# A change to a kernel

A Trainium2 kernel in Tile. Each change is traced through the code before it is run; then its result is given, and at the end why.

## The inputs

From the reference program:

~~~python
D_MODEL = 1024
BATCH = 1
SEQ = 512
DEPTH = 2
GRID_W = 64
D_MIX = D_MODEL
N_ATT_HEADS = 8
HEAD_DIM = 64
D_ATT = N_ATT_HEADS * HEAD_DIM
D_LRU = D_MIX - D_ATT
N_LRU_BLOCKS = 8
LRU_BLOCK = D_LRU // N_LRU_BLOCKS
WIN_H_MAX = 8
WIN_W = 16
CONV_LRU = 4
LRU_PAD = (2, 1)
LRU_C = 8.0
D_FF = 3 * D_MODEL
CONV_FFN = 3
D_IN = 3 * D_ATT + 2 * D_LRU
EPS = 1e-6
kernel_name = "hymba_natten_rglru_convffn_encoder"
_drawn_inputs = setup_inputs
def setup_inputs(seed: int = 0) -> dict:
    key = jax.random.key(seed)
    ks = jax.random.split(key, 20)
    f32 = jnp.float32
    nrm = lambda k, shape, s: jax.random.normal(k, shape, f32) * s
    a_c = jax.random.uniform(ks[8], (DEPTH, 2, D_LRU), f32, 0.9, 0.999)
    a0 = a_c ** (1.0 / LRU_C)
    lru_lam = jnp.log(a0) - jnp.log1p(-a0)
    return {
        "x": nrm(ks[0], (BATCH, SEQ, D_MODEL), 1.0),
        "g_mix": 1.0 + nrm(ks[1], (DEPTH, D_MODEL), 0.02),
        "w_in": nrm(ks[2], (DEPTH, D_MODEL, D_IN), D_MODEL ** -0.5),
        "rel_bias": nrm(ks[3], (DEPTH, N_ATT_HEADS, 2 * WIN_H_MAX - 1, 2 * WIN_W - 1), 0.5),
        "conv_lru_w": nrm(ks[4], (DEPTH, CONV_LRU, D_LRU), CONV_LRU ** -0.5),
        "conv_lru_b": nrm(ks[5], (DEPTH, D_LRU), 0.01),
        "lru_w": nrm(ks[6], (DEPTH, 2, 2, N_LRU_BLOCKS, LRU_BLOCK, LRU_BLOCK), LRU_BLOCK ** -0.5),
        "lru_b": nrm(ks[7], (DEPTH, 2, 2, D_LRU), 0.1),
        "lru_lam": lru_lam,
        "g_att": 1.0 + nrm(ks[9], (DEPTH, D_ATT), 0.02),
        "g_rec": 1.0 + nrm(ks[10], (DEPTH, D_LRU), 0.02),
        "w_out": nrm(ks[11], (DEPTH, D_MIX, D_MODEL), (2.0 * D_MIX) ** -0.5),
        "g_ffn": 1.0 + nrm(ks[12], (DEPTH, D_MODEL), 0.02),
        "w_up": nrm(ks[13], (DEPTH, D_MODEL, 2 * D_FF), D_MODEL ** -0.5),
        "conv_ffn_w": nrm(ks[14], (DEPTH, CONV_FFN, D_FF), CONV_FFN ** -0.5),
        "conv_ffn_b": nrm(ks[15], (DEPTH, D_FF), 0.01),
        "w_down": nrm(ks[16], (DEPTH, D_FF, D_MODEL), (2.0 * D_FF) ** -0.5),
        "g_final": 1.0 + nrm(ks[17], (D_MODEL,), 0.02),
    }
def setup_inputs(seed=0):
    import zlib
    import numpy as np
    out = dict(_drawn_inputs(seed))
    spreads = {}
    factors = {'g_att': 4.346, 'g_rec': 4.649, 'g_ffn': 4.16, 'conv_ffn_b': 8.0, 'g_final': 2.866}
    for name, (base, spread) in spreads.items():
        noise = np.random.default_rng([zlib.crc32(name.encode()), seed]).standard_normal(out[name].shape)
        drawn = base * np.exp(spread * noise) if base else spread * noise
        out[name] = __import__('jax').numpy.asarray(drawn.astype(out[name].dtype))
    for name, factor in factors.items():
        out[name] = (out[name] * factor).astype(out[name].dtype)
    return out
~~~

## The kernel

This version passes the check below.

~~~python
import math
from contextlib import ExitStack
import concourse.bass as bass
import concourse.tile as tile
from concourse import mybir
from concourse.masks import make_identity
from concourse._compat import with_exitstack
F32 = mybir.dt.float32
F32R = mybir.dt.float32r
AF = mybir.ActivationFunctionType
ALU = mybir.AluOpType
P = 128
D = 1024
T = 512
L = 2
H = 8
GW = 64
ROWS = T // GW
ND = D // P
DFF = 3 * D
NJ = DFF // P
DA = 512
NA = DA // P
EPS = 1e-6
MASKED = -1e30
HALF = NJ // 2
BLOCKS = [(0, 24, 0), (8, 32, 192), (24, 32, 192), (40, 24, 448)]
NBIAS = 640
def weight_plan():
    plan = []
    for l in range(L):
        def pairs(w, k0, nk, ms):
            for k in range(k0, k0 + nk, 2):
                plan.append((w, l, [(k + a, m) for a in range(2) for m in ms]))
        def column(w, m):
            plan.append((w, l, [(k, m) for k in range(8)]))
        pairs("w_in", 0, 8, [12, 13, 14, 15])
        for i in range(4):
            column("w_in", i)
            column("w_in", 4 + i)
            if i < 2:
                plan.append(("gate", l, [(2 * i + a, dg) for a in range(2) for dg in range(4)]))
        for i in range(8, 12):
            column("w_in", i)
        for i in range(16, 20):
            column("w_in", i)
        pairs("w_out", 0, 8, [0, 1, 2, 3])
        for m in range(4, 8):
            column("w_out", m)
        for hf in range(2):
            j0 = hf * HALF
            for j in range(j0, j0 + HALF):
                if j == 0:
                    pairs("w_up", 0, 8, [0, NJ, 1, NJ + 1])
                elif j > 1:
                    column("w_up", j)
                    column("w_up", NJ + j)
            pairs("w_down", j0, HALF, [0, 1, 2, 3])
            seq = [(j0 + k, m) for m in range(4, 8) for k in range(HALF)]
            for i in range(0, len(seq), 8):
                plan.append(("w_down", l, seq[i:i + 8]))
    return plan
COLS = {}
NCOLS = 0
for _l in range(L):
    for _n, _k in (("g_mix", 8), ("g_att", 4), ("g_rec", 4), ("g_ffn", 8), ("conv_lru_w", 16),
                   ("conv_lru_b", 4), ("conv_ffn_w", 72), ("conv_ffn_b", 24)):
        COLS[_n, _l] = NCOLS
        NCOLS += _k
for _n, _k in (("lru_b", 32), ("lru_lam", 16), ("g_final", 8)):
    COLS[_n] = NCOLS
    NCOLS += _k
@with_exitstack
def encoder(ctx: ExitStack, tc: tile.TileContext, x_d, w_d, cols_d, bias_d, out_d):
    nc = tc.nc
    plan = weight_plan()
    def pool(name, bufs, space=None):
        kw = {"space": space} if space is not None else {}
        return ctx.enter_context(tc.tile_pool(name=name, bufs=bufs, **kw))
    const = pool("const", 1)
    p_x = pool("p_x", 1)
    p_xg = pool("p_xg", 16)
    p_h = pool("p_h", 24)
    p_fb = pool("p_fb", 4)
    p_w4 = pool("p_w4", 1)
    p_t = pool("p_t", 12)
    p_r = pool("p_r", 3)
    p_s = pool("p_s", 8)
    p_raw = pool("p_raw", 4)
    p_hi = pool("p_hi", 4)
    p_lo = pool("p_lo", 4)
    p_b = pool("p_b", 2)
    PS = bass.MemoryType.PSUM
    ps_mm = pool("ps_mm", 3, PS)
    ps_s = pool("ps_s", 2, PS)
    ps_pt = pool("ps_pt", 2, PS)
    ps_o = pool("ps_o", 1, PS)
    def big(pl, tag, name, dt=F32):
        return pl.tile([P, T], dt, tag=tag, name=name)
    def psum(pl, name):
        return pl.tile([P, T], F32, tag="ps", name=name)
    def group_banks(which, name):
        if which == 0:
            return [psum(pl, f"{name}{i}") for i, pl in enumerate((ps_s, ps_s, ps_pt, ps_pt))]
        return [psum(pl, f"{name}{i}") for i, pl in enumerate((ps_mm, ps_mm, ps_mm, ps_o))]
    def f32(ap):
        return ap.bitcast(F32)
    def urgent(i=1):
        return tc.high_priority(offset=150) if i else ExitStack()
    raws, halves = {}, {}
    state = {"load": 0, "split": 0, "use": 0}
    AHEAD_LOAD, AHEAD_SPLIT = 6, 3
    def load_to(n):
        while state["load"] < min(n, len(plan)):
            i = state["load"]
            raws[i] = p_raw.tile([P, 1024], F32, tag="raw", name=f"raw{i}")
            nc.sync.dma_start(raws[i], w_d[i])
            state["load"] += 1
    def split_to(n):
        while state["split"] < min(n, len(plan)):
            i = state["split"]
            load_to(i + 1)
            raw = raws.pop(i)
            hi = p_hi.tile([P, 1024], F32R, tag="hi", name=f"hi{i}")
            lo = p_lo.tile([P, 1024], F32R, tag="lo", name=f"lo{i}")
            with urgent(i):
                nc.scalar.activation(hi, raw, AF.Copy)
                nc.vector.tensor_tensor(out=lo, in0=raw, in1=f32(hi), op=ALU.subtract)
            halves[i] = (hi, lo)
            state["split"] += 1
    def chunk(w, l, first):
        i = state["use"]
        assert plan[i][0] == w and plan[i][1] == l and plan[i][2][0] == first, (plan[i], w, l, first)
        split_to(i + 1 + AHEAD_SPLIT)
        load_to(i + 1 + AHEAD_LOAD)
        state["use"] += 1
        return halves.pop(i)
    def blk(c, i):
        return c[0][:, i * P:(i + 1) * P], c[1][:, i * P:(i + 1) * P]
    def mm3(ps, a, b, start, stop):
        nc.tensor.matmul(ps, a[0], b[0], start=start, stop=False)
        nc.tensor.matmul(ps, a[0], b[1], start=False, stop=False)
        nc.tensor.matmul(ps, a[1], b[0], start=False, stop=stop)
    def gemm_group(banks, w, l, k0, nk, ms, rhs, before_last=None):
        for k in range(0, nk, 2):
            if k == nk - 2 and before_last:
                before_last()
            rs = [rhs(k + a) for a in range(2)]
            c = chunk(w, l, (k0 + k, ms[0]))
            for a in range(2):
                for i in range(4):
                    mm3(banks[i], blk(c, 4 * a + i), rs[a], k + a == 0, k + a == nk - 1)
    def gemm_column(ps, w, l, m, rhs):
        c = chunk(w, l, (0, m))
        for k in range(8):
            mm3(ps, blk(c, k), rhs[k], k == 0, k == 7)
    cols = const.tile([P, NCOLS], F32, name="cols")
    x = []
    for k in range(ND):
        x.append(p_x.tile([P, T], F32, tag=f"x{k}", name=f"x{k}"))
    nc.scalar.dma_start(cols, cols_d)
    for k in range(ND):
        nc.sync.dma_start(x[k], x_d[k])
        if k % 2 == 0:
            load_to(k // 2 + 1)
    def col(name, i, l=None):
        o = COLS[name if l is None else (name, l)] + i
        return cols[:, o:o + 1]
    ones = const.tile([P, P], F32, name="ones")
    nc.gpsimd.memset(ones, 1.0)
    eps = const.tile([P, 1], F32, name="eps")
    nc.gpsimd.memset(eps, EPS)
    expo = const.tile([P, 4], F32, name="expo")
    nc.gpsimd.memset(expo, -0.5)
    ident = const.tile([P, P], F32, name="ident")
    make_identity(nc, ident)
    NL = 16
    lam = cols[:, COLS["lru_lam"]:COLS["lru_lam"] + NL]
    sp = const.tile([P, NL], F32, name="sp")
    spn = const.tile([P, NL], F32, name="spn")
    half_b = const.tile([P, 32], F32, name="half_b")
    def prepare_decay():
        e = const.tile([P, NL], F32, name="sp_e")
        s = const.tile([P, NL], F32, name="sp_s")
        s2 = const.tile([P, NL], F32, name="sp_s2")
        q = const.tile([P, NL], F32, name="sp_q")
        y = const.tile([P, NL], F32, name="sp_y")
        nc.vector.tensor_scalar(out=y, in0=lam, scalar1=-1.0, scalar2=None, op0=ALU.mult)
        nc.vector.tensor_tensor(out=s, in0=y, in1=lam, op=ALU.max)
        nc.scalar.activation(e, s, AF.Exp, scale=-1.0)
        nc.vector.tensor_scalar(out=s2, in0=e, scalar1=2.0, scalar2=None, op0=ALU.add)
        nc.vector.reciprocal(q, s2)
        nc.vector.tensor_tensor(out=s, in0=e, in1=q, op=ALU.mult)
        nc.vector.tensor_tensor(out=s2, in0=s, in1=s, op=ALU.mult)
        nc.vector.tensor_scalar(out=q, in0=s2, scalar1=1.0 / 17, scalar2=1.0 / 15, op0=ALU.mult, op1=ALU.add)
        for n in (13, 11, 9, 7, 5, 3, 1):
            nc.vector.tensor_tensor(out=q, in0=q, in1=s2, op=ALU.mult)
            nc.vector.tensor_scalar(out=q, in0=q, scalar1=1.0 / n, scalar2=None, op0=ALU.add)
        nc.vector.scalar_tensor_tensor(out=s, in0=s, scalar=2.0, in1=q, op0=ALU.mult, op1=ALU.mult)
        nc.vector.scalar_tensor_tensor(out=s, in0=y, scalar=0.0, in1=s, op0=ALU.max, op1=ALU.add)
        nc.vector.tensor_scalar(out=sp, in0=s, scalar1=4.0, scalar2=None, op0=ALU.mult)
        nc.vector.tensor_scalar(out=spn, in0=s, scalar1=-4.0, scalar2=None, op0=ALU.mult)
        nc.vector.tensor_scalar(out=half_b, in0=cols[:, COLS["lru_b"]:COLS["lru_b"] + 32],
                                scalar1=0.5, scalar2=None, op0=ALU.mult)
    def scaled_split(pl, tag, src, g, name):
        hi = big(pl, tag, name + "h", F32R)
        lo = big(pl, tag, name + "l", F32R)
        nc.scalar.activation(hi, src, AF.Copy, scale=g)
        nc.vector.scalar_tensor_tensor(out=lo, in0=src, scalar=g, in1=f32(hi), op0=ALU.mult, op1=ALU.subtract)
        return hi, lo
    def plain_split(pl, tag, src, name):
        hi = big(pl, tag, name + "h", F32R)
        lo = big(pl, tag, name + "l", F32R)
        nc.scalar.activation(hi, src, AF.Copy)
        nc.vector.tensor_tensor(out=lo, in0=src, in1=f32(hi), op=ALU.subtract)
        return hi, lo
    class Stats:
        def __init__(self, name):
            self.name = name
            self.acc = None
        def add(self, src):
            if self.acc is None:
                self.acc = big(p_r, "acc", self.name + "_acc")
                nc.scalar.activation(self.acc, src, AF.Square)
            else:
                sq = big(p_t, "t", self.name + "_sq")
                nc.scalar.activation(sq, src, AF.Square)
                nc.vector.tensor_tensor(out=self.acc, in0=self.acc, in1=sq, op=ALU.add)
        def columns(self, n):
            ps = psum(ps_mm, self.name + "_cps")
            for s in range(4):
                nc.tensor.matmul(ps[:, s:s + 1], self.acc[:, s * P:(s + 1) * P], ones[:, 0:1], start=True, stop=True)
            self.ms = p_s.tile([P, 4], F32, tag="ms", name=self.name + "_ms")
            nc.vector.tensor_scalar(out=self.ms, in0=ps[:, 0:4], scalar1=1.0 / n, scalar2=EPS,
                                    op0=ALU.mult, op1=ALU.add)
            self.r = p_s.tile([P, 4], F32, tag="rr", name=self.name + "_r")
            nc.gpsimd.tensor_tensor(out=self.r, in0=self.ms, in1=expo, op=ALU.pow)
            return self.r
        def rows(self, c):
            dg = big(p_t, "t", self.name + "_dg")
            for s in range(4):
                nc.vector.tensor_scalar(out=dg[:, s * P:(s + 1) * P], in0=ident, scalar1=c[:, s:s + 1], scalar2=None,
                                        op0=ALU.mult)
            ps = psum(ps_mm, self.name + "_rps")
            nc.tensor.matmul(ps, ones, dg, start=True, stop=True)
            r = big(p_r, "rb", self.name + "_rb")
            nc.scalar.activation(r, ps, AF.Copy)
            return r
        def rb(self, n):
            return self.rows(self.columns(n))
    def by_column(ap):
        return ap.rearrange("p (c r) -> p r c", r=ROWS)
    def by_row(ap):
        return ap.rearrange("p (r c) -> p r c", r=ROWS)
    class Scaled:
        def __init__(self, which, l):
            self.which, self.l = which, l
            self.st = Stats(f"{which}{l}")
            self.parts = {}
        def split(self, k):
            if k not in self.parts:
                self.parts[k] = scaled_split(p_xg, "xg", x[k], col(self.which, k, self.l),
                                             f"xg_{self.which}{self.l}_{k}")
            return self.parts[k]
        def ready(self, k):
            self.split(k)
            self.st.add(x[k])
    def layer(l, xn):
        xr_ps = group_banks(0, f"xr{l}_")
        rb = None
        def mix_norm():
            nonlocal rb
            if l == 0:
                for k in range(ND):
                    xn.ready(k)
            rb = xn.st.rb(D)
        gemm_group(xr_ps, "w_in", l, 0, 8, [12, 13, 14, 15], xn.split, mix_norm)
        xg = [xn.split(k) for k in range(ND)]
        if l == 0:
            prepare_decay()
        xc, xcs = [], []
        for t in range(4):
            xr = big(p_t, "t", f"xrs{l}_{t}")
            nc.vector.tensor_tensor(out=xr, in0=xr_ps[t], in1=rb, op=ALU.mult)
            c = big(p_h, "h", f"xc{l}_{t}")
            w = [col("conv_lru_w", 4 * k + t, l) for k in range(4)]
            nc.vector.tensor_scalar(out=c, in0=xr, scalar1=w[2], scalar2=col("conv_lru_b", t, l),
                                    op0=ALU.mult, op1=ALU.add)
            for dst, src, k in (((2, T), (0, T - 2), 0), ((1, T), (0, T - 1), 1), ((0, T - 1), (1, T), 3)):
                nc.vector.scalar_tensor_tensor(out=c[:, dst[0]:dst[1]], in0=xr[:, src[0]:src[1]], scalar=w[k],
                                               in1=c[:, dst[0]:dst[1]], op0=ALU.mult, op1=ALU.add)
            xc.append(c)
            xcs.append(plain_split(p_h, "h", c, f"xcs{l}_{t}"))
        fb = [None] * 4
        def lru_gates(t0, c):
            work = []
            four = p_w4.tile([P, 4 * T], F32, tag="w4", name=f"w4{l}{t0}")
            for t in (t0, t0 + 1):
                for d in range(2):
                    th_g = []
                    for g in range(2):
                        ps = psum(ps_mm, f"gp{l}{t}{d}{g}")
                        mm3(ps, blk(c, 4 * (t - t0) + 2 * d + g), xcs[t], True, True)
                        o = big(p_t, "t", f"gt{l}{t}{d}{g}") if g else four[:, len(work) * T:(len(work) + 1) * T]
                        i = ((l * 2 + d) * 2 + g) * 4 + t
                        nc.scalar.activation(o, ps, AF.Tanh, scale=0.5, bias=half_b[:, i:i + 1])
                        th_g.append(o)
                    tr, ti = th_g
                    i = (l * 2 + d) * 4 + t
                    a = big(p_t, "t", f"a{l}{t}{d}")
                    nc.scalar.activation(a, tr, AF.Exp, scale=spn[:, i:i + 1], bias=spn[:, i:i + 1])
                    nc.scalar.activation(tr, tr, AF.Tanh, scale=sp[:, i:i + 1], bias=sp[:, i:i + 1])
                    a2 = big(p_t, "t", f"a2{l}{t}{d}")
                    nc.scalar.activation(a2, a, AF.Square)
                    nc.vector.scalar_tensor_tensor(out=tr, in0=a2, scalar=1.0, in1=tr, op0=ALU.add, op1=ALU.mult)
                    nc.vector.scalar_tensor_tensor(out=ti, in0=ti, scalar=1.0, in1=xc[t], op0=ALU.add, op1=ALU.mult)
                    work.append((t, d, a, tr, ti))
            nc.scalar.activation(four, four, AF.Sqrt, scale=0.25)
            for t, d, a, w, ti in work:
                nc.vector.tensor_tensor(out=ti, in0=ti, in1=w, op=ALU.mult)
                if d == 0:
                    fb[t] = big(p_fb, "fb", f"fb{l}{t}")
                    nc.vector.tensor_tensor_scan(out=fb[t], data0=a, data1=ti, initial=0.0,
                                                 op0=ALU.mult, op1=ALU.add)
                else:
                    nc.vector.tensor_tensor_scan(out=w[:, ::-1], data0=a[:, ::-1], data1=ti[:, ::-1], initial=0.0,
                                                 op0=ALU.mult, op1=ALU.add)
                    nc.vector.tensor_tensor(out=fb[t], in0=fb[t], in1=w, op=ALU.add)
        q, k_ = [], []
        for i in range(4):
            for m, dst, nm in ((i, q, "q"), (4 + i, k_, "k")):
                ps = psum(ps_s if m < 4 else ps_pt, f"{nm}ps{l}{i}")
                gemm_column(ps, "w_in", l, m, xg)
                o = big(p_h, "h", f"{nm}{l}{i}")
                with urgent():
                    nc.vector.scalar_tensor_tensor(out=by_column(o), in0=by_row(ps), scalar=0.125 if m < 4 else 1.0,
                                                   in1=by_row(rb), op0=ALU.mult, op1=ALU.mult)
                dst.append(o)
            if i < 2:
                c = chunk("gate", l, (2 * i, 0))
                lru_gates(2 * i, c)
        vt = []
        for i in range(4):
            ps = psum(ps_s if i % 2 else ps_pt, f"vps{l}{i}")
            gemm_column(ps, "w_in", l, 8 + i, xg)
            o = big(p_h, "h", f"vt{l}{i}")
            with urgent():
                for src, dst, n in ((0, 8, 56), (56, 0, 8)):
                    nc.vector.tensor_tensor(out=by_column(o)[:, :, dst:dst + n], in0=by_row(ps)[:, :, src:src + n],
                                            in1=by_row(rb)[:, :, src:src + n], op=ALU.mult)
            vt.append(o)
        v, ve = [], []
        for s in range(4):
            ps = psum(ps_s if s % 2 else ps_pt, f"vtp{l}{s}")
            for i in range(4):
                nc.tensor.transpose(ps[:, i * P:(i + 1) * P], vt[i][:, s * P:(s + 1) * P], ident)
            if s:
                o = big(p_h, "h", f"v{l}{s}")
                nc.scalar.activation(o, ps, AF.Copy)
                v.append(o)
            else:
                for g in (1, 0):
                    o = big(p_h, "h", f"ve{l}{g}")
                    nc.vector.tensor_copy(o[0:64], ps[64 * g:64 * g + 64])
                    ve.append(o)
        rec_stats = Stats(f"rec{l}")
        att_stats = Stats(f"att{l}")
        recs = [None] * 4
        atts = [None] * 4
        def gate_tile(t):
            ps = psum(ps_mm, f"gate{l}{t}")
            gemm_column(ps, "w_in", l, 16 + t, xg)
            z = big(p_t, "t", f"z{l}{t}")
            nc.vector.tensor_tensor(out=z, in0=ps, in1=rb, op=ALU.mult)
            s = big(p_t, "t", f"zs{l}{t}")
            nc.scalar.activation(s, z, AF.Square)
            nc.vector.tensor_scalar(out=s, in0=s, scalar1=0.044715, scalar2=1.0, op0=ALU.mult, op1=ALU.add)
            nc.vector.tensor_tensor(out=s, in0=s, in1=z, op=ALU.mult)
            nc.scalar.activation(s, s, AF.Tanh, scale=math.sqrt(2.0 / math.pi))
            nc.vector.scalar_tensor_tensor(out=z, in0=s, scalar=1.0, in1=z, op0=ALU.add, op1=ALU.mult)
            nc.vector.scalar_tensor_tensor(out=fb[t], in0=fb[t], scalar=0.5, in1=z, op0=ALU.mult, op1=ALU.mult)
            rec_stats.add(fb[t])
        def finish_rec():
            f = p_s.tile([P, 4], F32, tag="f", name=f"f{l}")
            nc.vector.tensor_tensor(out=f, in0=att_stats.ms, in1=att_stats.r, op=ALU.mult)
            nc.vector.tensor_tensor(out=f, in0=f, in1=rec_stats.r, op=ALU.mult)
            rr = rec_stats.rows(f)
            for t in range(4):
                nc.vector.scalar_tensor_tensor(out=fb[t], in0=fb[t], scalar=col("g_rec", t, l), in1=rr,
                                               op0=ALU.mult, op1=ALU.mult)
                recs[t] = plain_split(p_xg, "xg", fb[t], f"rec{l}{t}")
        o_ps = [None]
        def scores(h):
            p0 = 64 * (h % 2)
            bt = p_b.tile([P, NBIAS], F32, tag="bias", name=f"bias{l}{h}")
            nc.sync.dma_start(bt, bias_d[l, h])
            qt = q[h // 2][p0:p0 + 64, :]
            kt = k_[h // 2][p0:p0 + 64, :]
            pr = [None] * 4
            mx = p_s.tile([P, 4], F32, tag="mx", name=f"mx{l}{h}")
            sm = p_s.tile([P, 4], F32, tag="sm", name=f"sm{l}{h}")
            for pair in ((1, 2), (0, 3)):
                ps = psum(ps_s, f"s{l}{h}{pair[0]}")
                st_ = big(p_t, "t", f"p{l}{h}{pair[0]}")
                for n, b in enumerate(pair):
                    kc0, w, bo = BLOCKS[b]
                    nk = ROWS * w
                    reg = ps[:, n * 256:n * 256 + nk]
                    nc.tensor.matmul(reg, qt[:, b * P:(b + 1) * P], kt[:, ROWS * kc0:ROWS * (kc0 + w)],
                                     start=True, stop=True)
                    s = st_[:, n * 256:n * 256 + nk]
                    nc.vector.tensor_tensor_reduce(out=s, in0=reg, in1=bt[:, bo:bo + nk], scale=1.0, scalar=-3e38,
                                                   op0=ALU.add, op1=ALU.max, accum_out=mx[:, b:b + 1])
                    pr[b] = s
            nc.vector.tensor_scalar(out=mx, in0=mx, scalar1=-1.0, scalar2=None, op0=ALU.mult)
            for b in (1, 2, 0, 3):
                nc.scalar.activation(pr[b], pr[b], AF.Exp, bias=mx[:, b:b + 1], accum_out=sm[:, b:b + 1])
            nc.vector.reciprocal(sm, sm)
            for b in (1, 2, 0, 3):
                nc.vector.tensor_scalar(out=pr[b], in0=pr[b], scalar1=sm[:, b:b + 1], scalar2=None, op0=ALU.mult)
            return pr
        def values(h, pr):
            p0 = 64 * (h % 2)
            ch = slice(64 * h, 64 * h + 64)
            pt1 = psum(ps_pt, f"pt1{l}{h}")
            for n, (b, c0) in enumerate(((1, 0), (1, 16), (2, 0), (2, 16))):
                nc.tensor.transpose(pt1[:, n * P:(n + 1) * P], pr[b][:, 8 * c0:8 * c0 + P], ident)
            t1 = big(p_t, "t", f"pt1s{l}{h}")
            nc.scalar.activation(t1, pt1, AF.Copy)
            pt2 = psum(ps_pt, f"pt2{l}{h}")
            for n, (b, c0, w) in enumerate(((0, 8, 16), (3, 0, 16), (0, 0, 8), (3, 16, 8))):
                nc.tensor.transpose(pt2[:8 * w, n * P:(n + 1) * P], pr[b][:, 8 * c0:8 * (c0 + w)], ident)
            t2 = big(p_t, "t", f"pt2s{l}{h}")
            nc.vector.tensor_copy(t2[:, 0:256], pt2[:, 0:256])
            nc.scalar.activation(t2[0:64, 256:512], pt2[0:64, 256:512], AF.Copy)
            if h % 2 == 0:
                o_ps[0] = psum(ps_o, f"o{l}{h}")
            o = o_ps[0]
            def pv(b, terms):
                for n, (vt, pt) in enumerate(terms):
                    nc.tensor.matmul(o[p0:p0 + 64, b * P:(b + 1) * P], vt, pt, start=n == 0, stop=n == 1)
            pv(1, ((v[0][:, ch], t1[:, 0:P]), (v[1][:, ch], t1[:, P:2 * P])))
            pv(2, ((v[1][:, ch], t1[:, 2 * P:3 * P]), (v[2][:, ch], t1[:, 3 * P:4 * P])))
            pv(0, ((v[0][:, ch], t2[:, 0:P]), (ve[0][0:64, ch], t2[0:64, 2 * P:3 * P])))
            pv(3, ((v[2][:, ch], t2[:, P:2 * P]), (ve[1][0:64, ch], t2[0:64, 3 * P:4 * P])))
            if h % 2:
                i = h // 2
                hi = big(p_h, "h", f"atth{l}{i}", F32R)
                lo = big(p_h, "h", f"attl{l}{i}", F32R)
                g = col("g_att", i, l)
                at = big(p_t, "t", f"att{l}{i}")
                nc.vector.tensor_copy(by_row(at), by_column(o))
                nc.scalar.activation(hi, at, AF.Copy, scale=g)
                nc.vector.scalar_tensor_tensor(out=lo, in0=at, scalar=g, in1=f32(hi), op0=ALU.mult, op1=ALU.subtract)
                atts[i] = (hi, lo)
                att_stats.add(at)
        pr = {0: scores(0)}
        gate_tile(0)
        pr[1] = scores(1)
        for h in range(H):
            if h + 2 < H:
                pr[h + 2] = scores(h + 2)
            values(h, pr.pop(h))
            if h < 3:
                gate_tile(h + 1)
            if h == 4:
                rec_stats.columns(DA)
        ra = None
        def att_norm():
            nonlocal ra
            att_stats.columns(DA)
            finish_rec()
            ra = att_stats.rows(att_stats.r)
        def add_scaled(m, ps, r, nm):
            u = big(p_t, "t", nm)
            nc.vector.tensor_tensor(out=u, in0=ps, in1=r, op=ALU.mult)
            nc.vector.tensor_tensor(out=x[m], in0=x[m], in1=u, op=ALU.add)
        banks = group_banks(0, f"oa{l}")
        for k in range(0, 8, 2):
            if k == 2:
                att_norm()
            rs = atts if k < 4 else recs
            c = chunk("w_out", l, (k, 0))
            for a in range(2):
                for i in range(4):
                    mm3(banks[i], blk(c, 4 * a + i), rs[(k + a) % 4], k + a == 0, k + a == 7)
        xn2 = Scaled("g_ffn", l)
        for m in range(4):
            add_scaled(m, banks[m], ra, f"oas{l}{m}")
            xn2.ready(m)
        for m in range(4, 8):
            ps = psum(ps_mm, f"ob{l}{m}")
            gemm_column(ps, "w_out", l, m, atts + recs)
            add_scaled(m, ps, ra, f"oas{l}{m}")
            xn2.ready(m)
        rbf = [None]
        hs = {}
        def mlp_tile(j, pa, pl_):
            ua = big(p_t, "t", f"ua{l}{j}")
            nc.vector.tensor_tensor(out=ua, in0=pa, in1=rbf[0], op=ALU.mult)
            c = big(p_t, "t", f"uc{l}{j}")
            w = [col("conv_ffn_w", NJ * k + j, l) for k in range(3)]
            nc.vector.tensor_scalar(out=c, in0=ua, scalar1=w[1], scalar2=None, op0=ALU.mult)
            nc.vector.scalar_tensor_tensor(out=c[:, 1:], in0=ua[:, :T - 1], scalar=w[0], in1=c[:, 1:],
                                           op0=ALU.mult, op1=ALU.add)
            nc.vector.scalar_tensor_tensor(out=c[:, :T - 1], in0=ua[:, 1:], scalar=w[2], in1=c[:, :T - 1],
                                           op0=ALU.mult, op1=ALU.add)
            nc.scalar.activation(c, c, AF.Gelu_apprx_tanh, bias=col("conv_ffn_b", j, l))
            nc.vector.tensor_tensor(out=c, in0=pl_, in1=c, op=ALU.mult)
            hs[j] = plain_split(p_h, "h", c, f"h{l}_{j}")
        def ffn_norm():
            rbf[0] = xn2.st.rb(D)
        xn_next = Scaled("g_mix", l + 1)
        for hf in range(2):
            j0 = hf * HALF
            for j in range(j0, j0 + HALF):
                if j == 0:
                    banks = group_banks(0, f"up{l}")
                    gemm_group(banks, "w_up", l, 0, 8, [0, NJ, 1, NJ + 1], xn2.split, ffn_norm)
                    xg2 = [xn2.split(k) for k in range(ND)]
                    mlp_tile(0, banks[0], banks[1])
                    mlp_tile(1, banks[2], banks[3])
                elif j > 1:
                    pa = psum(ps_mm, f"pa{l}{j}")
                    gemm_column(pa, "w_up", l, j, xg2)
                    pl_ = psum(ps_s if j % 2 else ps_pt, f"pl{l}{j}")
                    gemm_column(pl_, "w_up", l, NJ + j, xg2)
                    mlp_tile(j, pa, pl_)
            def summed(m, ps):
                add_scaled(m, ps, rbf[0], f"dns{l}{hf}{m}")
                if hf == 1:
                    if l + 1 < L:
                        xn_next.ready(m)
                    else:
                        xn_next.st.add(x[m])
            banks = group_banks(0, f"dn{l}{hf}")
            gemm_group(banks, "w_down", l, j0, HALF, [0, 1, 2, 3], lambda k: hs[j0 + k])
            for m in range(4):
                summed(m, banks[m])
            n = 0
            for m in range(4, 8):
                ps = psum(ps_mm, f"dn{l}{hf}{m}")
                for k in range(HALF):
                    if n % 8 == 0:
                        c = chunk("w_down", l, (j0 + k, m))
                    mm3(ps, blk(c, n % 8), hs[j0 + k], k == 0, k == HALF - 1)
                    n += 1
                summed(m, ps)
        return xn_next
    xn = Scaled("g_mix", 0)
    for l in range(L):
        xn = layer(l, xn)
    rf = xn.st.rb(D)
    for k in range(ND):
        o = big(p_t, "t", f"out{k}")
        nc.vector.scalar_tensor_tensor(out=o, in0=x[k], scalar=col("g_final", k), in1=rf, op0=ALU.mult, op1=ALU.mult)
        (nc.sync if k % 2 else nc.scalar).dma_start(out_d[k], o)
def lay_out(inputs):
    import numpy as np
    a = {k: np.asarray(v) for k, v in inputs.items()}
    x_t = np.ascontiguousarray(a["x"][0].T).reshape(ND, P, T)
    blocks = {}
    for n in ("w_in", "w_out", "w_up", "w_down"):
        w = a[n]
        blocks[n] = w.reshape(L, w.shape[1] // P, P, w.shape[2] // P, P).transpose(0, 1, 3, 2, 4)
    gate = np.zeros((L, 4, 4, P, P), np.float32)
    for s in range(2):
        for d in range(2):
            for g in range(2):
                gate[:, :, 2 * d + g, 64 * s:64 * s + 64, 64 * s:64 * s + 64] = a["lru_w"][:, d, g, s::2]
    blocks["gate"] = gate
    plan = weight_plan()
    w_s = np.empty((len(plan), P, 8, P), np.float32)
    for i, (n, l, bs) in enumerate(plan):
        for b, (k, m) in enumerate(bs):
            w_s[i, :, b] = blocks[n][l, k, m]
    w_s = w_s.reshape(len(plan), P, 8 * P)
    cols = np.zeros((P, NCOLS), np.float32)
    def put(o, v):
        v = v.reshape(-1, P)
        cols[:, o:o + v.shape[0]] = v.T
    for l in range(L):
        for n in ("g_mix", "g_att", "g_rec", "g_ffn", "conv_lru_w", "conv_lru_b", "conv_ffn_w", "conv_ffn_b"):
            put(COLS[n, l], a[n][l])
    for n in ("lru_b", "lru_lam", "g_final"):
        put(COLS[n], a[n])
    rel = a["rel_bias"]
    bias = np.full((L, H, 16, ROWS, NBIAS), MASKED, np.float32)
    for q0, (kc0, w, bo) in ((0, BLOCKS[0]), (16, BLOCKS[1]), (48, BLOCKS[3])):
        part = bias[..., bo:bo + ROWS * w].reshape(L, H, 16, ROWS, w, ROWS)
        for qr in range(ROWS):
            for c in range(16):
                qc = q0 + c
                s = min(max(qc - 8, 0), GW - 16)
                win = rel[:, :, 7 - qr:15 - qr, s - qc + 15:s - qc + 31]
                part[:, :, c, qr, s - kc0:s - kc0 + 16, :] = win.transpose(0, 1, 3, 2)
        bias[..., bo:bo + ROWS * w] = part.reshape(L, H, 16, ROWS, ROWS * w)
    bias = bias.reshape(L, H, P, NBIAS)
    return {"in_x": x_t, "in_w": w_s, "in_cols": cols, "in_bias": bias}
def kernel(**inputs):
    import numpy as np
    import concourse.bacc as bacc
    from concourse.bass_utils import run_bass_kernel_spmd
    nc = bacc.Bacc("TRN2", target_bir_lowering=False, num_devices=1)
    arrays = lay_out(inputs)
    args = [nc.dram_tensor(n, v.shape, mybir.dt.from_np(v.dtype), kind="ExternalInput").ap()
            for n, v in arrays.items()]
    args.append(nc.dram_tensor("out_y", (ND, P, T), F32, kind="ExternalOutput").ap())
    with tile.TileContext(nc) as tc:
        encoder(tc, *args)
    r = run_bass_kernel_spmd(nc, [arrays], core_ids=[0])
    y = r.results[0]["out_y"].reshape(D, T)
    return np.ascontiguousarray(y.T).reshape(1, T, D)
~~~

## The check

Each version is built for the chip and then run in the instruction-level simulator with its race detector on. The run must end, and the outputs must be finite and agree with the reference within bounds. A version can fail by a data race, a semaphore race, a deadlock, NaN or inf, wrong values, a read of memory that it has not written, or a refusal by the build. The simulator fills memory that was never written with NaN and refuses most reads of bytes that still belong to an earlier tile. Tile gives a tile its slot at its first write; tiles of one tag take their slots in the order in which the code first writes them, while other ready work may be reordered; a deadlock over slots is found when the kernel is built. The race detector takes semaphore waits and drains, with what follows from them, as order. Queue order serves between TensorE's matmuls and transposes, except in the row-tile case below; on another engine it does not order a compute instruction's write after an earlier compute instruction's read, whatever the distance. It also counts as data races, when nothing orders them, two engines on one PSUM bank and 32-partition quadrant, reads included; two matmuls from different row tiles of one tiling mode into one bank and quadrant; and two Pool instructions in which different Q7 cores both read or both write the same 16 partitions, the cores being counted from each operand's start partition. A wait on an engine's compute instruction covers its earlier compute instructions. Most reads of SBUF or PSUM bytes last written under another tensor's name are refused, padding included.

## Change 1, to the kernel above

~~~diff
--- before.py
+++ after.py
@@ -26,6 +26,7 @@
 HALF = NJ // 2
 BLOCKS = [(0, 24, 0), (8, 32, 192), (24, 32, 192), (40, 24, 448)]
 NBIAS = 640
+MIX_ORDER = (8, 16, 9, 17, 18, 10, 19, 11)
 def weight_plan():
     plan = []
     for l in range(L):
@@ -40,9 +41,7 @@
             column("w_in", 4 + i)
             if i < 2:
                 plan.append(("gate", l, [(2 * i + a, dg) for a in range(2) for dg in range(4)]))
-        for i in range(8, 12):
-            column("w_in", i)
-        for i in range(16, 20):
+        for i in MIX_ORDER:
             column("w_in", i)
         pairs("w_out", 0, 8, [0, 1, 2, 3])
         for m in range(4, 8):
@@ -81,6 +80,7 @@
     p_x = pool("p_x", 1)
     p_xg = pool("p_xg", 16)
     p_h = pool("p_h", 24)
+    p_e = pool("p_e", 3)
     p_fb = pool("p_fb", 4)
     p_w4 = pool("p_w4", 1)
     p_t = pool("p_t", 12)
@@ -217,7 +217,7 @@
     class Stats:
         def __init__(self, name):
             self.name = name
-            self.acc = None
+            self.acc = self.ms = self.r = None
         def add(self, src):
             if self.acc is None:
                 self.acc = big(p_r, "acc", self.name + "_acc")
@@ -339,30 +339,22 @@
             if i < 2:
                 c = chunk("gate", l, (2 * i, 0))
                 lru_gates(2 * i, c)
-        vt = []
-        for i in range(4):
-            ps = psum(ps_s if i % 2 else ps_pt, f"vps{l}{i}")
+        v, first = [None] * 4, [None] * 4
+        def value_tile(i):
+            ps = psum(ps_mm, f"vps{l}{i}")
             gemm_column(ps, "w_in", l, 8 + i, xg)
             o = big(p_h, "h", f"vt{l}{i}")
             with urgent():
                 for src, dst, n in ((0, 8, 56), (56, 0, 8)):
                     nc.vector.tensor_tensor(out=by_column(o)[:, :, dst:dst + n], in0=by_row(ps)[:, :, src:src + n],
                                             in1=by_row(rb)[:, :, src:src + n], op=ALU.mult)
-            vt.append(o)
-        v, ve = [], []
-        for s in range(4):
-            ps = psum(ps_s if s % 2 else ps_pt, f"vtp{l}{s}")
-            for i in range(4):
-                nc.tensor.transpose(ps[:, i * P:(i + 1) * P], vt[i][:, s * P:(s + 1) * P], ident)
-            if s:
-                o = big(p_h, "h", f"v{l}{s}")
-                nc.scalar.activation(o, ps, AF.Copy)
-                v.append(o)
-            else:
-                for g in (1, 0):
-                    o = big(p_h, "h", f"ve{l}{g}")
-                    nc.vector.tensor_copy(o[0:64], ps[64 * g:64 * g + 64])
-                    ve.append(o)
+            tp = psum(ps_mm, f"vtp{l}{i}")
+            for s in range(4):
+                nc.tensor.transpose(tp[:, s * P:(s + 1) * P], o[:, s * P:(s + 1) * P], ident)
+            v[i] = big(p_h, "h", f"v{l}{i}")
+            nc.scalar.activation(v[i], tp, AF.Copy)
+            first[i] = p_e.tile([64, P], F32, tag="first", name=f"vf{l}{i}")
+            nc.vector.tensor_copy(first[i], tp[64:P, 0:P])
         rec_stats = Stats(f"rec{l}")
         att_stats = Stats(f"att{l}")
         recs = [None] * 4
@@ -408,6 +400,10 @@
                     reg = ps[:, n * 256:n * 256 + nk]
                     nc.tensor.matmul(reg, qt[:, b * P:(b + 1) * P], kt[:, ROWS * kc0:ROWS * (kc0 + w)],
                                      start=True, stop=True)
+                for n, b in enumerate(pair):
+                    kc0, w, bo = BLOCKS[b]
+                    nk = ROWS * w
+                    reg = ps[:, n * 256:n * 256 + nk]
                     s = st_[:, n * 256:n * 256 + nk]
                     nc.vector.tensor_tensor_reduce(out=s, in0=reg, in1=bt[:, bo:bo + nk], scale=1.0, scalar=-3e38,
                                                    op0=ALU.add, op1=ALU.max, accum_out=mx[:, b:b + 1])
@@ -421,7 +417,7 @@
             return pr
         def values(h, pr):
             p0 = 64 * (h % 2)
-            ch = slice(64 * h, 64 * h + 64)
+            vh = [v[h // 2][:, s * P + p0:s * P + p0 + 64] for s in range(4)]
             pt1 = psum(ps_pt, f"pt1{l}{h}")
             for n, (b, c0) in enumerate(((1, 0), (1, 16), (2, 0), (2, 16))):
                 nc.tensor.transpose(pt1[:, n * P:(n + 1) * P], pr[b][:, 8 * c0:8 * c0 + P], ident)
@@ -439,10 +435,10 @@
             def pv(b, terms):
                 for n, (vt, pt) in enumerate(terms):
                     nc.tensor.matmul(o[p0:p0 + 64, b * P:(b + 1) * P], vt, pt, start=n == 0, stop=n == 1)
-            pv(1, ((v[0][:, ch], t1[:, 0:P]), (v[1][:, ch], t1[:, P:2 * P])))
-            pv(2, ((v[1][:, ch], t1[:, 2 * P:3 * P]), (v[2][:, ch], t1[:, 3 * P:4 * P])))
-            pv(0, ((v[0][:, ch], t2[:, 0:P]), (ve[0][0:64, ch], t2[0:64, 2 * P:3 * P])))
-            pv(3, ((v[2][:, ch], t2[:, P:2 * P]), (ve[1][0:64, ch], t2[0:64, 3 * P:4 * P])))
+            pv(1, ((vh[1], t1[:, 0:P]), (vh[2], t1[:, P:2 * P])))
+            pv(2, ((vh[2], t1[:, 2 * P:3 * P]), (vh[3], t1[:, 3 * P:4 * P])))
+            pv(0, ((vh[1], t2[:, 0:P]), (first[h // 2][:, p0:p0 + 64], t2[0:64, 2 * P:3 * P])))
+            pv(3, ((vh[3], t2[:, P:2 * P]), (vh[0][0:64], t2[0:64, 3 * P:4 * P])))
             if h % 2:
                 i = h // 2
                 hi = big(p_h, "h", f"atth{l}{i}", F32R)
@@ -454,17 +450,21 @@
                 nc.vector.scalar_tensor_tensor(out=lo, in0=at, scalar=g, in1=f32(hi), op0=ALU.mult, op1=ALU.subtract)
                 atts[i] = (hi, lo)
                 att_stats.add(at)
-        pr = {0: scores(0)}
-        gate_tile(0)
-        pr[1] = scores(1)
+        order = list(MIX_ORDER)
+        def filler():
+            if order:
+                i = order.pop(0)
+                value_tile(i - 8) if i < 16 else gate_tile(i - 16)
+                if 19 not in order and rec_stats.r is None:
+                    rec_stats.columns(DA)
+        pr = {0: scores(0), 1: scores(1)}
+        filler()
+        filler()
         for h in range(H):
             if h + 2 < H:
                 pr[h + 2] = scores(h + 2)
             values(h, pr.pop(h))
-            if h < 3:
-                gate_tile(h + 1)
-            if h == 4:
-                rec_stats.columns(DA)
+            filler()
         ra = None
         def att_norm():
             nonlocal ra
~~~

### Trace

1. Hunks in order.
- `MIX_ORDER = (8, 16, 9, 17, 18, 10, 19, 11)`: a new constant.
- `weight_plan`: `w_in` columns 8-11 and 16-19 now follow it; touches chunk order and tags raw, hi, lo.
- New pool `p_e`, 3 slots.
- `Stats.__init__`: `ms` and `r` start as None.
- `value_tile(i)` replaces the vt/v/ve block: `ps`, `tp` from `ps_mm`; `o`, `v[i]` from `p_h`; `first[i]` [64,128] from `p_e`.
- `scores`: both matmuls of a pair precede both reduces, in one `ps_s` bank.
- `values`: `vh` slices of `v[h // 2]` replace `ch`; four `pv` lines get new operands.
- Head loop: `filler()` pops the order and calls `rec_stats.columns`.

2. Do plan and use agree? `chunk` asserts `plan[i][2][0] == first`. `filler` runs twice before the loop (8, 16), then after h=0..5 (9, 17, 18, 10, 19, 11); after h=6 and 7 `order` is empty. `value_tile(i - 8)` asks for column `8 + i`, `gate_tile(i - 16)` for `16 + t`, which is the popped number each time. `lay_out` calls the same `weight_plan`, so DRAM follows. All eight chunks are used before `chunk("w_out", l, (0, 0))`.

3. Is `v[h // 2]` written before `values(h)` reads it?
- h=0,1 need v[0]: pop 8, before the loop.
- h=2,3 need v[1]: pop 9, after h=0.
- h=4,5 need v[2]: pop 10, after h=3, one step ahead of its first reader.
- h=6,7 need v[3]: pop 11, after h=5, again just ahead.
`first[i]` is written in the same call. No None is sliced on any trip.

4. `rec_stats.columns(DA)`. The test `19 not in order` first holds after h=4, and it is evaluated after `gate_tile(3)` has run `rec_stats.add(fb[3])`, the fourth add. After h=5, `r` is set and the call is skipped. `finish_rec` finds `rec_stats.r` defined, from a complete sum; a fresh `Stats` serves each layer.

5. Layout of v. Old: bank s held tokens `s*128..` on partitions and channel tile i at columns `i*P`; the list was v[0]=s1, v[1]=s2, v[2]=s3, `ve[0]` = s0 partitions 64-127 (g=1 first), `ve[1]` = s0 partitions 0-63. New: `tp[:, s * P:(s + 1) * P]` is token block s of channel tile i. Old `ch` = 64h equals tile h//2, offset `p0`; `vh[s]` takes columns `s*P + p0`. For h=5: v[2], columns 192:256 for s=1, channels 256+64..., matching old 320:384.
So old v[0], v[1], v[2] are vh[1], vh[2], vh[3], as the four `pv` lines have them. `pv(0)` used `ve[0]`; `first` is `tp[64:P, 0:P]`, s0 upper half. `pv(3)` used `ve[1]`; `vh[0][0:64]` is s0 lower half. By the shift `(0, 8, 56), (56, 0, 8)`, s0 partitions 0-63 hold grid columns 56-63, which block 3 (kc0=40, c0=16) needs, and 64-127 hold columns 0-7, which block 0 needs. The pairing is right.

6. Written bytes and operands. `o` gets destinations 8:64 and 0:8 over all 8 rows, the whole tile. Four transposes fill 512 fp32 columns of `tp`, one bank, without accumulation. `v[i]` is copied whole, `first[i]` whole. The K=64 matmuls take `first[..]` or `vh[0][0:64]` with `t2[0:64, ...]`: both operands start at partition 0, so the Trainium skill's rule in "TensorE: Matmul & The Clock Gate", that the row position follow the operands' start partition, is met and no second row tile writes the `ps_o` bank. The VectorE copy has one PSUM input and an fp32 SBUF output; GpSimd touches no PSUM.

7. Two engines on `tp`. `nc.scalar.activation(v[i], tp, AF.Copy)` reads all quadrants; `nc.vector.tensor_copy(first[i], tp[64:P, 0:P])` reads quadrants 2 and 3 of that bank. The Trainium skill, "PSUM — Partial Sum Buffer", counts a ScalarE read against a VectorE read as a collision. Are they ordered? Both name the one tile `tp`, and Tile's bank tracking serialises two engines on one bank within a tensor; the next owner of the slot waits for the release, which depends on both readers. That wait closes it.

8. Split loop in `scores`. Pair (1,2): regions 0:256 and 256:512; pair (0,3): 0:192 and 256:448. The second `start=True` clears the bank's written-bits but leaves the data, and no later matmul adds onto the first region, so the first reduce reads intact scores. Both matmuls share `p0`, one row tile. With `scores(0)` (p0=0) and `scores(1)` (p0=64) now adjacent, could two row tiles meet in a bank? `ps_s` has 2 slots: s01 and s00 take them, s11 needs a release, which follows the VectorE reduces, which waited on head 0's matmuls. The chain orders them. `kc0, w, bo, nk, reg` are recomputed in the second loop.

9. Slots, in code order.
- `p_e` (3): first[0] last read at h=1; first[3] is written after h=5. At most two are needed together.
- `ps_mm` (3): `vps` is read into `o`, then `vtp`; each is freed by instructions inside `value_tile`.
- `p_h` (24): xc 4, xcs 8, q/k 8 make 20; the first twelve are last read in `lru_gates`. Upper bound later: 8 q/k + 1 vt + 4 v + 8 atts = 21.
- `p_t` (12): three live `pr` hold 6, plus t1, t2, at, sq gives 10; at a filler 4 + z, s, sq gives 7.
- `p_xg` (16): xg fills it until `value_tile(3)`; `recs` come later in `finish_rec`.
- tag rb (3): rb, rr, ra. Tag acc (3): rec and att overlap.
- hi/lo (4): `chunk(i)` splits up to i+3 and needs chunk i-1 freed, whose matmuls precede the call. Tag bias (2) is freed inside each `scores`.
The slots that `value_tile` takes in `p_e`, `ps_mm` and `p_h` are freed by earlier code, so no cycle forms through them.

10. SBUF bytes per partition. p_x 16384, p_xg 32768, p_h 49152, p_fb 8192, p_w4 8192, p_t 24576, p_r 12288, raw/hi/lo 49152: 200704. p_b 5120. p_s: five tags × 8 × 32 = 1280. const: cols 336 × 4 = 1344, ones 512, ident 512, eps 32, expo 32, sp and spn 128, half_b 128, five temporaries 320: 3008. Subtotal 210112; `p_e` adds 3 × 512 = 1536, total 211648. The Trainium skill, "SBUF — State Buffer", gives 224 KiB less 16 KiB, 212992 bytes, stated as approximate. The margin is 1344 bytes. The body of `make_identity` is left out. PSUM stays at 3+2+2+1 = 8 banks.

11. Weighing. No fault follows from the printed lines: order, layout, written bytes and slot counts all hold. The thinnest point is space, 1344 bytes under an approximate limit, which would show as a refusal at build. The riskiest new access is the VectorE read `tp[64:P, 0:P]` beside the ScalarE copy of `tp`, closed by both lines naming the single tile from `tp = psum(ps_mm, ...)`. The version is expected to build, run to the end and match the reference.

Verdict before the run: it passes the check (chance of passing: 80 in 100).

### Result

The version passed the check.

## Why change 1 passed

A near version failed with a data race:

~~~text
PsumBankConflict: PSUM bank conflict (core 0): PE WRITE(o00_1060) and the earlier PE WRITE(o00_1060) both use PSUM bank 7, partitions 0-31, and nothing orders them: the earlier instruction is PE instruction #447 and engine PE is only synchronized with PE instructions through #441. PSUM collision: two Tensor Engine matmuls from different row tiles (stationary operands at SBUF partitions 64 and 0, tiling mode 64x64) write the same PSUM bank quadrant (partitions 0-63 and 0-63) without ordering. The PE array runs different row tiles of one tiling mode concurrently; on trn2 this is NRT error 1004 (PSUM_COLLISION) at 4 or more fp32 columns per matmul and silently wrong sums at 1-2 columns.
[cut]
~~~

From that version to this one:

~~~diff
--- before.py
+++ after.py
@@ -81,4 +81,5 @@
     p_xg = pool("p_xg", 16)
     p_h = pool("p_h", 24)
+    p_e = pool("p_e", 3)
     p_fb = pool("p_fb", 4)
     p_w4 = pool("p_w4", 1)
@@ -339,5 +340,5 @@
                 c = chunk("gate", l, (2 * i, 0))
                 lru_gates(2 * i, c)
-        v = [None] * 4
+        v, first = [None] * 4, [None] * 4
         def value_tile(i):
             ps = psum(ps_mm, f"vps{l}{i}")
@@ -353,4 +354,6 @@
             v[i] = big(p_h, "h", f"v{l}{i}")
             nc.scalar.activation(v[i], tp, AF.Copy)
+            first[i] = p_e.tile([64, P], F32, tag="first", name=f"vf{l}{i}")
+            nc.vector.tensor_copy(first[i], tp[64:P, 0:P])
         rec_stats = Stats(f"rec{l}")
         att_stats = Stats(f"att{l}")
@@ -426,6 +429,5 @@
             t2 = big(p_t, "t", f"pt2s{l}{h}")
             nc.vector.tensor_copy(t2[:, 0:256], pt2[:, 0:256])
-            nc.scalar.activation(t2[0:64, 256:384], pt2[0:64, 384:512], AF.Copy)
-            nc.scalar.activation(t2[64:128, 256:384], pt2[0:64, 256:384], AF.Copy)
+            nc.scalar.activation(t2[0:64, 256:512], pt2[0:64, 256:512], AF.Copy)
             if h % 2 == 0:
                 o_ps[0] = psum(ps_o, f"o{l}{h}")
@@ -436,6 +438,6 @@
             pv(1, ((vh[1], t1[:, 0:P]), (vh[2], t1[:, P:2 * P])))
             pv(2, ((vh[2], t1[:, 2 * P:3 * P]), (vh[3], t1[:, 3 * P:4 * P])))
-            pv(0, ((vh[0][64:128], t2[64:128, 2 * P:3 * P]), (vh[1], t2[:, 0:P])))
-            pv(3, ((vh[3], t2[:, P:2 * P]), (vh[0][0:64], t2[0:64, 2 * P:3 * P])))
+            pv(0, ((vh[1], t2[:, 0:P]), (first[h // 2][:, p0:p0 + 64], t2[0:64, 2 * P:3 * P])))
+            pv(3, ((vh[3], t2[:, P:2 * P]), (vh[0][0:64], t2[0:64, 3 * P:4 * P])))
             if h % 2:
                 i = h // 2
~~~

The most fragile place is the pair of 64-deep matmuls in `pv(0)` and `pv(3)`, which write the same partitions of the one `ps_o` tile `o`. The Trainium skill, "PSUM — Partial Sum Buffer", states that two TensorE writes from different row tiles of one tiling mode collide in one bank and quadrant. The message agrees, and the check gives such a pair no queue order.

The near version fed `pv(0)` from `vh[0][64:128]` and `t2[64:128, ...]`, while `pv(3)` used `vh[0][0:64]`. Its message names `o00` (layer 0, head 0), tiling mode 64x64 and stationary operands at partitions 64 and 0. It quotes no lines, but these are likely the pair, being the only 64-deep matmuls into `o`. Their columns, 0:128 and 384:512, differ, but they share the bank.

Here `nc.vector.tensor_copy(first[i], tp[64:P, 0:P])` moves the upper half down to partition 0, and the single copy `t2[0:64, 256:512]` keeps both moving operands there. `vh[0][0:64]` still stands in `pv(3)`, but its partner now uses the same row tile, where TensorE's queue order serves. The `ve` copies did this job in the original kernel. Behaviour on the chip: not run.

The trace in hindsight. Step 6 decided it: both 64-deep matmuls start at partition 0, so "no second row tile writes the `ps_o` bank", the very conflict the near version met. Step 11 ranked the two reads of `tp` as riskiest instead. The sums recount to 210112 and 211648 bytes, with a margin of 1344. Step 10 rested on an approximate limit, an assumed 32-byte padding and the left-out body of `make_identity`; step 7 rested on Tile ordering two engines on one bank. The pass settles both for the build and the simulator.

To carry over. When a change re-slices the operands of matmuls with fewer than 128 contraction rows, list each one's start partition and its output bank and quadrant. Two different row tiles of one tiling mode must not write one bank and quadrant without a wait or an explicit drain between them, even in disjoint columns.
